# A change to a kernel

A Trainium2 kernel in raw Bass. Each change is traced through the code before it is run; then its result is given, and at the end why.

## The inputs

From the reference program:

~~~python
D_MODEL = 2048
BATCH = 1
SEQ = 256
DEPTH = 2
N_A_LAYERS = DEPTH // 2
N_B_LAYERS = DEPTH - N_A_LAYERS
POOL_WINDOWS = (2, 4, 8, 16)
N_POOL_GROUPS = len(POOL_WINDOWS)
POOL_GROUP_DIM = D_MODEL // N_POOL_GROUPS
HEAD_DIM = 128
N_HEADS = D_MODEL // HEAD_DIM
Q_BLOCK = 128
N_GROUPS = 4
EXPERTS_PER_GROUP = 4
N_EXPERTS = N_GROUPS * EXPERTS_PER_GROUP
TOP_K_IN_GROUP = 2
D_FF_EXPERT = D_MODEL // 4
EPS = 1e-6
kernel_name = "hybrid_pool_stickbreak_hmoe"
_drawn_inputs = setup_inputs
def setup_inputs(seed: int = 0) -> dict:
    key = jax.random.key(seed)
    ks = jax.random.split(key, 20)
    f32 = jnp.float32
    D, C, HD, F = D_MODEL, POOL_GROUP_DIM, HEAD_DIM, D_FF_EXPERT
    def nrm(k, shape, fan_in):
        return jax.random.normal(k, shape, f32) * fan_in ** -0.5
    def gain(k, shape):
        return 1.0 + 0.05 * jax.random.normal(k, shape, f32)
    return {
        "x": jax.random.normal(ks[0], (BATCH, SEQ, D), f32),
        "norm_mix": gain(ks[1], (DEPTH, D)),
        "norm_ffn": gain(ks[2], (DEPTH, D)),
        "pool_w": nrm(ks[3], (N_A_LAYERS, N_POOL_GROUPS, C, C), C),
        "pool_scale": gain(ks[4], (N_A_LAYERS, D)),
        "kv_norm": gain(ks[5], (D,)),
        "w_kv": nrm(ks[6], (D, 2 * D), D),
        "k_norm": gain(ks[7], (HD,)),
        "w_q": nrm(ks[8], (N_B_LAYERS, D, D), D),
        "q_norm": gain(ks[9], (N_B_LAYERS, HD)),
        "w_o": nrm(ks[10], (N_B_LAYERS, D, D), D),
        "moe_w_grp": nrm(ks[11], (DEPTH, D, N_GROUPS), D),
        "moe_b_grp": 0.01 * jax.random.normal(ks[12], (DEPTH, N_GROUPS), f32),
        "moe_w_rt": nrm(ks[13], (DEPTH, N_GROUPS, D, EXPERTS_PER_GROUP), D),
        "moe_b_rt": 0.01 * jax.random.normal(ks[14], (DEPTH, N_GROUPS, EXPERTS_PER_GROUP), f32),
        "moe_w_gate": nrm(ks[15], (DEPTH, N_EXPERTS, D, F), D),
        "moe_w_up": nrm(ks[16], (DEPTH, N_EXPERTS, D, F), D),
        "moe_w_down": nrm(ks[17], (DEPTH, N_EXPERTS, F, D), F),
    }
def setup_inputs(seed=0):
    import zlib
    import numpy as np
    out = dict(_drawn_inputs(seed))
    spreads = {}
    factors = {'k_norm': 3.891, 'q_norm': 3.918, 'moe_b_grp': 5.177, 'moe_b_rt': 4.401}
    for name, (base, spread) in spreads.items():
        noise = np.random.default_rng([zlib.crc32(name.encode()), seed]).standard_normal(out[name].shape)
        drawn = base * np.exp(spread * noise) if base else spread * noise
        out[name] = __import__('jax').numpy.asarray(drawn.astype(out[name].dtype))
    for name, factor in factors.items():
        out[name] = (out[name] * factor).astype(out[name].dtype)
    return out
~~~

## The kernel

This version passes the check below. Parts that the changes do not touch are left out, as marked.

~~~python
from contextlib import ExitStack
import numpy as np
import concourse.bass as bass
from concourse import mybir
F32 = mybir.dt.float32
BF16 = mybir.dt.bfloat16
I32 = mybir.dt.int32
ALU = mybir.AluOpType
ACT = mybir.ActivationFunctionType
AX_X = mybir.AxisListType.X
P = 128
SEQ = 256
D = 2048
NT = SEQ // P
KD = D // P
NG = 4
# ... lines 17 to 19 left out
NH = D // HD
HG = NH // NG
# ... lines 22 to 25 left out
CAP = 64
# ... lines 27 to 29 left out
SLOTS = 12
# ... lines 31 to 53 left out
EPS = 1e-6
BIG = 1e30
F32R = mybir.dt.float32r
ZC = SEQ + P
C_ID, C_TRI, C_IOTA = 0, 128, 256
C_TIE = C_IOTA + CAP
C_STACK = C_TIE + 16
C_EARLY = C_STACK + 20
C_NSUF, C_NONE, C_ADD = C_EARLY, C_EARLY + 128, C_EARLY + 256
C_END = C_ADD + ZC
REACH = 16
BAND = P + REACH + P
V_MIX, V_Q, V_KV, V_FFN, V_HEAD, V_END = 0, 16, 32, 48, 80, 82
def constant_table():
    c = np.zeros((P, C_END), np.float32)
# ... lines 69 to 71 left out
    c[:, C_NSUF:C_NSUF + P] = -(row >= col).astype(np.float32)
    c[:, C_NONE:C_NONE + P] = -1.0
    seen = (row < col).astype(np.float32)
    c[:, C_ADD:C_ADD + ZC] = (np.concatenate([seen, np.ones((P, P), np.float32), seen], 1) - 1.0) * BIG
    c[:, C_IOTA:C_IOTA + CAP] = np.arange(1, CAP + 1)
    c[:, C_TIE:C_TIE + 16] = [-2.0 ** -126 if j < e else 0.0 for e in range(4) for j in range(4)]
    c[:, C_STACK:C_STACK + 20] = row % 32 == np.arange(20)
    return c
def band_table():
    src, dst = np.arange(SEQ)[:, None], np.arange(SEQ)[None, :]
# ... lines 82 to 86 left out
def build(nc, x, norm_mix, norm_ffn, pool_w, pool_scale, kv_norm, w_kv, k_norm, w_q, q_norm, w_o,
          w_grp, b_grp, w_rt, b_rt, w_gate, w_up, w_down, table, bands, out):
    with ExitStack() as ctx:
        def sb(name, shape, dt=F32):
            return ctx.enter_context(nc.sbuf_tensor(name, shape, dt))
        def sem(name):
# ... lines 93 to 99 stand in the diff
        w_route = sb("w_route", [P, 2 * KD * 20 + 12])
        ssq_part = sb("ssq_part", [P, NT, NBLK])
        ssq = sb("ssq", [P, NT])
        rs = sb("rs", [P, NT])
# ... lines 104 to 106 left out
        half = sb("half", [P, NT * HG])
        head_ssq = sb("head_ssq", [P, NT, HG])
        head_rs = sb("head_rs", [P, NT, HG])
# ... lines 110 to 114 left out
        KB = 1024
        ARENA = -(-nc.sbuf_base // 32) * 32
        sb("arena", [P, 102 * KB // 4])
        def at(offset, name, shape, dt=F32):
            return nc.alloc_sbuf_tensor_at(name, shape, dt, offset=ARENA + offset)
        xs = at(0, "xs", [P, 2, KD, SEQ], F32R)
# ... lines 121 to 133 left out
        xr = at(56 * KB, "xr", [P, 8, SEQ])
        xr_all = at(56 * KB, "xr_all", [P, KD, SEQ])
        parts = at(72 * KB, "parts", [P, 3, NT, D], BF16)
        rest = at(96 * KB, "rest", [P, NT, BLK])
        junk = at(100 * KB, "junk", [P, BLK], BF16)
        oT = at(56 * KB, "oT", [P, NH, SEQ])
        kT = at(72 * KB, "kT", [P, HG, SEQ])
# ... lines 141 to 148 stand in the diff
        y_hi = at(0, "y_hi", [P, NBLK, BLK], F32R)
        xg = at(8 * KB, "xg", [P, 2, KD, CAP])
        silu_g = at(16 * KB, "silu_g", [CAP, FF])
# ... lines 152 to 154 left out
        logitsT = at(24 * KB, "logitsT", [P, SEQ])
        putT = at(25 * KB, "putT", [P, SEQ], F32R)
# ... lines 157 to 179 left out
        last_putT = at(98 * KB, "last_putT", [P, SEQ], F32R)
        ident = const[:, C_ID:C_ID + P]
        tri = const[:, C_TRI:C_TRI + P]
        iota = const[:, C_IOTA:C_IOTA + CAP]
        tie = const[:, C_TIE:C_TIE + 16].rearrange("p (e j) -> p e j", e=4)
        ps = ctx.enter_context(nc.psum_tensor("ps", [P, 8, 512], F32))
# ... lines 186 to 197 left out
        late_loaded = sem("late_loaded")
# ... lines 199 to 252 left out
        head_normed = sem("head_normed")
        heads_turned = sem("heads_turned")
        heads_out = sem("heads_out")
        z_done = sem("z_done")
# ... lines 257 to 262 stand in the diff
        o_done = sem("o_done")
        o_out = sem("o_out")
        stored = sem("stored")
        START_MOE = [NG, NG + MOE_SLOTS + NG * SLOTS + NBLK * 4]
# ... lines 267 to 328 left out
        BAND_BANKS = (0, 1, 2, 3, 0, 1, 6, 7)
# ... lines 330 to 337 left out
        PUT_BANKS = ((4, 5), (2, 3), (4, 5), (6, 7))
        X_BANKS = (2, 3, 0, 1, 2, 3, 6, 7)
        LAST_DOWN = (16, 20)
        HALF = BLK // 2
# ... lines 342 to 347 stand in the diff
        def rest_tiles(t):
            return rest[:, t].rearrange("q (j p) -> q j p", j=8)
        def resid_tiles(t, c):
            return resid[:, t, c * BLK:(c + 1) * BLK].rearrange("q (p j) -> q j p", j=8)
# ... lines 352 to 357 left out
        def _(sp):
            def load(n, src, dst=None, i=0, per=0):
                if n >= SLOTS:
                    before, value = when_read(n - SLOTS)
                    sp.wait_ge(before, value + i * per * (2 if before is unit_lo else 1))
                sp.dma_start(four(n) if dst is None else dst, src).then_inc(slot_loaded[n % SLOTS], 16)
# ... lines 364 to 376 left out
            def moe(l):
                n0 = START_MOE[l]
                for m in ISSUE_ORDER[l] + list(range(FIRST, AHEAD)):
                    e, part = m // SLOTS, m % SLOTS
                    if m in EXTRA_OF:
# ... lines 382 to 395 left out
                        sp.dma_start(row.rearrange("p (k c) -> p k c", k=4) if part < 8 else row,
                                     expert_load(l, e, part)).then_inc(extra_loaded[j], 16)
                    else:
                        n = n0 + RING_OF[m]
                        load(n, expert_load(l, e, part), ring_view(n, part))
# ... lines 401 to 427 left out
                count = sp.value_load(flags[0:1, l:l + 1], min_val=0, max_val=SEQ)
# ... lines 429 to 444 left out
            sp.dma_start(const[:, 0:C_EARLY], table[:, 0:C_EARLY]).then_inc(table_loaded, 16)
# ... lines 446 to 466 left out
            sp.dma_start(const[:, C_EARLY:C_END], table[:, C_EARLY:C_END]).then_inc(late_loaded, 16)
# ... lines 468 to 483 left out
        def _(pool):
# ... lines 485 to 487 left out
            def left(l, c):
# ... lines 489 to 492 left out
                nc.gpsimd.tensor_tensor(rest_tiles(1), resid_tiles(1, c), resid_top(1, c),
                                        ALU.subtract).then_inc(rest_done[1], 1)
            def third(l, c, t):
                pool.wait_ge(rest_done[t], NBLK * l + c + 1)
                nc.gpsimd.tensor_tensor(in_tiles(2, t, c), rest_tiles(t), rest_top(t),
                                        ALU.subtract).then_inc(lo_done[t], 1)
# ... lines 499 to 531 left out
        def _(act):
# ... lines 533 to 535 left out
            def unit(u, n, h, gain=None, used=True, i=0, per_u=0, per_n=0):
# ... lines 537 to 540 left out
                if gain is None:
                    nc.scalar.activation(dst, four(n)[:, 2 * h:2 * h + 2, :], ACT.Copy).then_inc(unit_hi, 1)
# ... lines 543 to 553 left out
            def first(l, c, t):
                act.wait_ge(resid_added, (0, ADD_O)[l] + 2 * c + t + 1)
                nc.scalar.activation(in_tiles(0, t, c), resid_top(t, c), ACT.Copy).then_inc(hi_done, 1)
# ... lines 557 to 561 left out
            def router_rows(l, c):
                act.wait_ge(turned, TURN_ROUTE[l] + 2 * c + 1)
                nc.scalar.activation(xr[:, 4 * (c % 2):4 * (c % 2) + 2, :],
                                     ps[:, turn_bank(l, c), :].rearrange("p (k t) -> p k t", k=2),
                                     ACT.Copy).then_inc(xr_act, 1)
            def logits_out(l):
                act.wait_ge(route_mm, 4 * l + 1)
                nc.scalar.activation(logitsT[:, :], ps[:, 6, 0:SEQ], ACT.Copy).then_inc(hidT_done, 1)
            def second(l, c, t):
                act.wait_ge(rest_done[t], NBLK * l + c + 1)
                nc.scalar.activation(in_tiles(1, t, c), rest_top(t), ACT.Copy).then_inc(mid_done[t], 1)
            def moe(l, between=None):
# ... lines 574 to 579 left out
                def expert_in(i, b):
# ... lines 581 to 585 left out
                    nc.scalar.activation(hidT[:, b], ps[:, 1 - b, 0:KF * CAP].rearrange("p (k s) -> p k s", k=KF),
                                         ACT.Copy).then_inc(hidT_done, 1)
                def y_out(b, c, y):
                    h = c % 2
                    nc.scalar.activation(y[CAP * b:CAP * b + CAP, c, :], ps[CAP * h:CAP * h + CAP, 2 + c // 2, :],
                                         ACT.Copy).then_inc(y_hi_done, 1)
                def pair(i):
                    for b in range(2):
                        expert_in(i, b)
                        if b == 0:
                            nc.scalar.activation(putT[:, :], ps[:, 1, SEQ:2 * SEQ], ACT.Copy).then_inc(putT_done, 1)
# ... lines 597 to 601 left out
                def last_pairs(between=None):
                    pair(NPAIR - 2)
                    for b in range(2):
# ... lines 605 to 609 left out
                        nc.scalar.activation(hidT[:, b], ps[:, 0, 0:KF * CAP].rearrange("p (k s) -> p k s", k=KF),
                                             ACT.Copy).then_inc(hidT_done, 1)
                        if b == 0:
                            nc.scalar.activation(last_putT[:, :], ps[:, 0, SEQ:2 * SEQ], ACT.Copy).then_inc(putT_done, 1)
# ... lines 614 to 616 left out
                    def last_y(c):
                        act.wait_ge(slot_read, n0 + SLOTS * LAST + 8 + c + 1)
                        for h in range(2):
                            nc.scalar.activation(last_y_hi[CAP:2 * CAP, c, h * HALF:(h + 1) * HALF],
                                                 last_y_ps(c, h), ACT.Copy).then_inc(y_hi_done, 1)
                    for c in range(NBLK):
                        last_y(c)
                    if between is not None:
                        between()
                    act.wait_ge(mix_done, 8 * NPAIR * (l + 1) - 1)
                    nc.scalar.activation(resid[:, 0, 3 * BLK:], ps[:, PUT_BANKS[3][0], :], ACT.Copy).then_inc(row0_added, 1)
                act.wait_ge(route_dve, 3 * (l + 1))
                count = act.value_load(flags[0:1, l:l + 1], min_val=0, max_val=SEQ)
                with act.If(count > CAP):
                    last_pairs()
                    with act.Fori(0, EXP) as e:
                        for t in range(NT):
# ... lines 634 to 637 left out
                            nc.scalar.activation(o_hidT[:, :, :], ps[:, 2, :].rearrange("p (k s) -> p k s", k=KF),
                                                 ACT.Copy).then_inc(over[l]["hidT"], 1)
                    act.wait_ge(over[l]["added"], 4 * NT * EXP)
                    if between is not None:
# ... lines 642 to 653 left out
            def pooled_hi(b):
                act.wait_ge(turned, b + 1)
                for k in range(2):
                    last = nc.scalar.activation(xs[:, 0, 2 * b + k, :], ps[:, BAND_BANKS[b], k * SEQ:(k + 1) * SEQ], ACT.Copy,
# ... lines 658 to 685 left out
            first(0, 2, 0)
# ... lines 687 to 693 left out
            first(0, 2, 1)
            first(0, 3, 0)
            first(0, 3, 1)
# ... lines 697 to 703 left out
            def projected(g, kind):
                for t in range(NT):
# ... lines 706 to 709 left out
                    dst = vrow[:, t, :] if kind == 2 else raw[:, t].rearrange("p h d -> p (h d)")
                    nc.scalar.activation(dst, ps[:, 4 + t, :], ACT.Copy, scale=rs[:, t:t + 1]).then_inc(proj_out, 1)
            def heads(g, kind):
                for t in range(NT):
                    act.wait_ge(heads_turned, 4 * g + 2 * kind + t + 1)
                    nc.scalar.activation((kT, qT)[kind][:, :, t * P:(t + 1) * P],
                                         ps[:, 6 + t, :].rearrange("p (h q) -> p h q", h=HG),
# ... lines 717 to 730 stand in the diff
                nc.scalar.activation(junk_att[:, :], resid[:, t, :], ACT.Square,
                                     accum_out=ssq[:, t:t + 1]).then_inc(ssq_done, 1)
            def group(g, i, first=False, last=False):
                G = g + i
                def units(*js):
                    for j in js:
                        att_unit(g, j, True, i)
                if first:
                    square_rows(0)
                else:
                    units(2)
                    exp_terms(G - 1)
                    units(3)
                    log_terms(G - 1)
# ... lines 745 to 751 stand in the diff
                units(10, 11)
                if not first:
                    weights(G - 1)
                units(12, 13)
                heads(G, 0)
                units(14, 15, 16, 17)
                projected(G, 1)
                units(18, 19, 20, 21)
                heads(G, 1)
                units(22, 23)
# ... lines 762 to 764 left out
                else:
                    units(24, 25)
                projected(G, 2)
            def o_unit(j):
                unit(UNIT_O + j, START_O + j // 2, j % 2)
            def turned_hi(b):
                act.wait_ge(turned, TURN_ATT + b + 1)
                nc.scalar.activation(xs[:, 0, 2 * b:2 * b + 2, :],
                                     ps[:, X_BANKS[b], :].rearrange("p (k t) -> p k t", k=2),
                                     ACT.Copy).then_inc(xs_hi, 1)
# ... lines 775 to 788 left out
            group(0, 0, first=True)
# ... lines 790 to 792 left out
            def o_chunk(c):
                if c == 0:
                    act.wait_ge(unit_used, UNIT_O)
                if c < 3:
                    act.wait_ge(o_out, 2 * c + 2)
                    nc.scalar.activation(xs[:, 0, 4 * c:4 * c + 4, :], oT[:, 4 * c:4 * c + 4, :],
                                         ACT.Copy).then_inc(xs_hi, 1)
                else:
                    for b in range(2):
                        act.wait_ge(o_done, 2 * c + b + 1)
                        nc.scalar.activation(xs[:, 0, 12 + 2 * b:14 + 2 * b, :].rearrange("p h t -> p (h t)"), ps[:, 6 + b, :],
                                             ACT.Copy).then_inc(xs_hi, 1)
# ... lines 805 to 835 left out
            first(1, 3, 0)
            logits_out(1)
            first(1, 3, 1)
# ... lines 839 to 842 left out
        def _(dve):
# ... lines 844 to 848 left out
            def per_feature(gain, n, width):
                return gain.unsqueeze(2).to_broadcast([P, n, width])
            def unit(u, n, h, gain=None, i=0, per_u=0):
# ... lines 852 to 854 left out
                if gain is None:
                    nc.vector.tensor_tensor(ws[:, b, 1], src, ws[:, b, 0].bitcast(F32), ALU.subtract).then_inc(unit_lo, 1)
# ... lines 857 to 862 left out
            def left(l, c, t):
# ... lines 864 to 867 left out
                nc.vector.tensor_tensor(rest_tiles(t), resid_tiles(t, c), resid_top(t, c),
                                        ALU.subtract).then_inc(rest_done[t], 1)
            def third(l, c):
                dve.wait_ge(rest_done[0], NBLK * l + c + 1)
                nc.vector.tensor_tensor(in_tiles(2, 0, c), rest_tiles(0), rest_top(0),
                                        ALU.subtract).then_inc(lo_done[0], 1)
# ... lines 874 to 877 left out
            def mean_square(n, whole):
# ... lines 879 to 881 left out
                nc.vector.tensor_scalar(ssq[:, :], ssq[:, :], 1.0 / D, EPS, ALU.mult, ALU.add).then_inc(ms_done, 1)
            def moe(l, between=None):
# ... lines 884 to 907 left out
                nc.vector.scalar_tensor_tensor(out=member[:, :, :].rearrange("p t (g e) -> p t g e", g=NG),
                                               in0=place[:, :, 1:5, :], scalar=1.5, in1=wide(GROUP, NG),
                                               op0=ALU.is_lt, op1=ALU.mult).then_inc(member_done, 1)
                step(nc.vector.tensor_reduce(TOP1, LOGITS, AX_X, ALU.max))
                nc.vector.tensor_tensor(GROUP_EXP, LOGITS[:, :, 0, :], TOP1[:, :, 0:1].to_broadcast([P, NT, 4]),
                                        ALU.subtract).then_inc(route_dve, 1)
# ... lines 914 to 925 left out
                def scales_out(n, b, rows):
                    dve.wait_ge(scales_gathered, n)
                    nc.vector.tensor_reduce(slot_scale[:, b, :], rows.rearrange("p (a s) -> p a s", a=2),
                                            AX_X, ALU.add).then_inc(slot_scale_done, 1)
                def tokens_half(n, b, h):
                    dve.wait_ge(gathered, 2 * n + h - 1)
                    nc.vector.tensor_tensor(
                        xg[:, b, 8 * h:8 * h + 8, :], ps[:, 6 + h, :].rearrange("p (k s) -> p k s", k=8),
                        per_feature(ffn_gain[:, l, 8 * h:8 * h + 8], 8, CAP), ALU.mult).then_inc(xg_done, 1)
                def tokens_quarter(q):
# ... lines 936 to 940 left out
                    nc.vector.tensor_tensor(
                        xg[:, 0, 4 * q:4 * q + 4, :], ps[:, 6 + q % 2, at:at + 4 * CAP].rearrange("p (k s) -> p k s", k=4),
                        per_feature(ffn_gain[:, l, 4 * q:4 * q + 4], 4, CAP), ALU.mult).then_inc(
# ... lines 944 to 955 left out
                nc.vector.tensor_tensor(DIFF, TOP2, TOP1, ALU.subtract).then_inc(route_dve, 1)
# ... lines 957 to 992 left out
                def add_rows(i):
                    for m in range(8):
# ... lines 995 to 997 left out
                        nc.vector.tensor_tensor(rb, rb, ps[:, 4 + t, :], ALU.add).then_inc(resid_added, 1)
                def pair(i, before=None):
                    if before is not None:
                        add_rows(before)
                    for b in range(2):
                        dve.wait_ge(silu_done, EXP * l + 2 * i + b + 1)
                        nc.vector.scalar_tensor_tensor(out=hid[:, :], in0=ps[CAP:2 * CAP, b, :],
                                                       scalar=slot_scale[:, b, 1:2], in1=silu_g[:, :],
                                                       op0=ALU.mult, op1=ALU.mult).then_inc(hid_done, 1)
# ... lines 1007 to 1011 left out
                        for c in range(NBLK):
                            h = c % 2
                            dve.wait_ge(y_hi_done, NBLK * ((EXP + 1) * l + 2 * i + b) + c + 1)
                            nc.vector.tensor_tensor(y_lo[c][CAP * b:CAP * b + CAP, :], ps[CAP * h:CAP * h + CAP, 2 + c // 2, :],
                                                    y_hi[CAP * b:CAP * b + CAP, c, :].bitcast(F32),
                                                    ALU.subtract).then_inc(y_lo_done, 1)
                def last_pairs(between=None):
# ... lines 1019 to 1021 left out
                    for b in range(2):
# ... lines 1023 to 1025 left out
                        nc.vector.scalar_tensor_tensor(out=hid[:, :], in0=ps[CAP:2 * CAP, b, :],
                                                       scalar=slot_scale[:, b, 1:2], in1=silu_g[:, :],
                                                       op0=ALU.mult, op1=ALU.mult).then_inc(hid_done, 1)
                        if b == 0:
                            tokens_out(G0 + LAST + 1, 1)
                    for c in range(NBLK):
                        h = c % 2
                        dve.wait_ge(y_hi_done, NBLK * ((EXP + 1) * l + LAST - 1) + c + 1)
                        nc.vector.tensor_tensor(last_y_lo[0:CAP, c, :], ps[CAP * h:CAP * h + CAP, 2 + c // 2, :],
                                                last_y_hi[0:CAP, c, :].bitcast(F32), ALU.subtract).then_inc(y_lo_done, 1)
                    def last_y(c):
                        for h in range(2):
                            cols = slice(h * HALF, (h + 1) * HALF)
                            dve.wait_ge(y_hi_done, NBLK * ((EXP + 1) * l + LAST) + 2 * c + h + 1)
                            nc.vector.tensor_tensor(last_y_lo[CAP:2 * CAP, c, cols], last_y_ps(c, h),
                                                    last_y_hi[CAP:2 * CAP, c, cols].bitcast(F32),
                                                    ALU.subtract).then_inc(y_lo_done, 1)
                    def last_add(c, t):
                        dve.wait_ge(mix_done, 8 * NPAIR * l + 8 * i + 2 * c + t + 1)
                        rb = resid[:, t, c * BLK:(c + 1) * BLK]
                        nc.vector.tensor_tensor(rb, rb, ps[:, PUT_BANKS[c][t], :], ALU.add).then_inc(resid_added, 2 if c == 3 else 1)
# ... lines 1047 to 1064 left out
                with dve.If(most_count > CAP):
# ... lines 1066 to 1068 left out
                    for n in range(4 * NT):
                        t, k = n // 4, 4 * (n % 4)
                        dve.wait_ge(over[l]["rows"], n + 1)
                        nc.vector.tensor_tensor(xr_all[:, k:k + 4, t * P:(t + 1) * P],
                                                ps[:, n, :].rearrange("p (k s) -> p k s", k=4),
                                                per_feature(ffn_gain[:, l, k:k + 4], 4, P),
                                                ALU.mult).then_inc(over[l]["xr"], 1)
                    with dve.Fori(0, EXP) as e:
                        for t in range(NT):
                            dve.wait_ge(over[l]["silu"], NT * e + t + 1)
                            nc.vector.scalar_tensor_tensor(out=o_hid[:, :], in0=ps[:, 1, :], scalar=rs[:, t:t + 1],
                                                           in1=o_silu[:, :], op0=ALU.mult,
                                                           op1=ALU.mult).then_inc(over[l]["hid"], 1)
                            dve.wait_ge(over[l]["down"], NT * e + t + 1)
                            for c in range(NBLK):
                                rb = resid[:, t, c * BLK:(c + 1) * BLK]
                                nc.vector.scalar_tensor_tensor(
                                    out=rb, in0=ps[:, 4 + c, :], scalar=over_gate[:, t, bass.ds(e, 1)],
                                    in1=rb, op0=ALU.mult, op1=ALU.add).then_inc(over[l]["added"], 1)
# ... lines 1088 to 1101 left out
            def pooled_lo(b):
                dve.wait_ge(xs_hi, b + 1)
                for k in range(2):
                    last = nc.vector.scalar_tensor_tensor(
                        out=xs[:, 1, 2 * b + k, :], in0=ps[:, BAND_BANKS[b], k * SEQ:(k + 1) * SEQ],
                        scalar=vecs[:, V_MIX + 2 * b + k:V_MIX + 2 * b + k + 1],
                        in1=xs[:, 0, 2 * b + k, :].bitcast(F32), op0=ALU.mult, op1=ALU.subtract)
                last.then_inc(xs_lo, 1)
            def route_weights():
                dve.wait_ge(vec_turned, 2)
                for l in range(2):
                    nc.vector.tensor_tensor(
                        w_route[:, 320 * l:320 * l + 320].rearrange("p (k r e) -> p k r e", r=5, e=4),
                        ps[:, 6 + l, 0:320].rearrange("p (e r k) -> p k r e", e=4, r=5),
                        vecs[:, V_FFN + KD * l:V_FFN + KD * l + KD].unsqueeze(2).unsqueeze(3).to_broadcast([P, KD, 5, 4]),
                        ALU.mult).then_inc(vec_done, 1)
# ... lines 1118 to 1120 left out
            def mixed_in(g, t):
# ... lines 1122 to 1127 left out
                nc.vector.tensor_tensor(mixed, mixed, scale_rows[g], ALU.mult).then_inc(mixed_done, 1)
                rb = resid[:, t, g * BLK:(g + 1) * BLK]
                dve.wait_ge(mixed_done, 2 * g + t + 1)
                nc.vector.tensor_tensor(rb, rb, mixed, ALU.add).then_inc(resid_added, 1)
# ... lines 1132 to 1140 left out
            nc.vector.tensor_scalar(vecs[:, V_END - 1:V_END], vecs[:, V_END - 1:V_END], HD ** -0.5, None, ALU.mult)
# ... lines 1142 to 1186 left out
            def head_squares(g, kind):
                for t in range(NT):
                    dve.wait_ge(proj_out, 6 * g + 2 * kind + t + 1)
                    nc.vector.tensor_tensor(squares[:, :, :], raw[:, t], raw[:, t], ALU.mult).then_inc(sq_done, 1)
                    dve.wait_ge(sq_done, 8 * g + 4 * kind + 2 * t + 1)
                    nc.vector.tensor_reduce(head_ssq[:, t, :], squares[:, :, :], AX_X, ALU.add).then_inc(sq_done, 1)
                    dve.wait_ge(sq_done, 8 * g + 4 * kind + 2 * t + 2)
                nc.vector.tensor_scalar(head_ssq[:, :, :], head_ssq[:, :, :], 1.0 / HD, EPS,
                                        ALU.mult, ALU.add).then_inc(head_sums, 1)
            def head_scale(g, kind):
                dve.wait_ge(head_rs_done, 2 * g + kind + 1)
                nc.vector.tensor_tensor(raw[:, :, :, :], raw[:, :, :, :],
                                        head_rs[:, :, :].unsqueeze(3).to_broadcast([P, NT, HG, HD]),
# ... lines 1200 to 1218 stand in the diff
                    dve.wait_ge(o_done, 2 * g + b + 1)
                    nc.vector.tensor_copy(oT[:, bass.ds(HG * g + 2 * b, 2), :],
                                          ps[:, 6 + b, :].rearrange("p (h q) -> p h q", h=2)).then_inc(o_out, 1)
            def group(g, i, first=False, last=False):
                G = g + i
                def units(*js):
                    for j in js:
                        att_unit(g, j, i)
                if not first:
                    units(2, 3)
                    softplus(G - 1)
                units(4, 5)
                if first:
# ... lines 1232 to 1238 stand in the diff
                units(11)
                if not first:
                    shift(G - 1)
                units(12, 13, 14, 15, 16, 17)
                if not first:
                    outputs(G - 1)
                head_squares(G, 1)
                units(18)
                head_scale(G, 1)
                units(19, 20, 21, 22, 23)
# ... lines 1249 to 1251 left out
                else:
                    units(24, 25)
            def o_unit(j):
                unit(UNIT_O + j, START_O + j // 2, j % 2)
            def turned_lo(b):
                dve.wait_ge(xs_hi, 8 + b + 1)
                nc.vector.tensor_tensor(xs[:, 1, 2 * b:2 * b + 2, :],
                                        ps[:, X_BANKS[b], :].rearrange("p (k t) -> p k t", k=2),
                                        xs[:, 0, 2 * b:2 * b + 2, :].bitcast(F32), ALU.subtract).then_inc(xs_lo, 1)
# ... lines 1261 to 1274 left out
            group(0, 0, first=True)
# ... lines 1276 to 1278 left out
            def o_chunk(c):
                if c < 3:
                    dve.wait_ge(xs_hi, 16 + c + 1)
                    nc.vector.tensor_tensor(xs[:, 1, 4 * c:4 * c + 4, :], oT[:, 4 * c:4 * c + 4, :],
                                            xs[:, 0, 4 * c:4 * c + 4, :].bitcast(F32), ALU.subtract).then_inc(xs_lo, 1)
                else:
                    for b in range(2):
                        k = 12 + 2 * b
                        dve.wait_ge(xs_hi, 16 + c + b + 1)
                        nc.vector.tensor_tensor(xs[:, 1, k:k + 2, :].rearrange("p h t -> p (h t)"), ps[:, 6 + b, :],
                                                xs[:, 0, k:k + 2, :].rearrange("p h t -> p (h t)").bitcast(F32),
                                                ALU.subtract).then_inc(xs_lo, 1)
# ... lines 1291 to 1303 left out
            for c in range(NBLK):
# ... lines 1305 to 1307 left out
                for t in range(NT):
# ... lines 1309 to 1313 left out
                    nc.vector.tensor_tensor(rb, rb, ps[:, 4 + t, :], ALU.add).then_inc(resid_added, 1)
# ... lines 1315 to 1330 left out
        def _(pe):
            mm = nc.tensor.matmul
            def unit(u, tiles, first, last_unit, free=None, i=0, per_u=0, bank=4):
                pe.wait_ge(unit_lo, u + 1 + i * per_u)
                b = u % UNIT_BUFS
                for t in range(NT):
                    if first and free is not None:
# ... lines 1338 to 1381 left out
            def moe(l, between=None):
# ... lines 1383 to 1395 left out
                mm(ps[:, 7, 80:96], before, member[:, 1, :], start=False, stop=True).then_inc(route_mm, 1)
                mm(ps[:, 5, 0:EXP], every, member[:, 0, :], start=True, stop=False)
                mm(ps[:, 5, 0:EXP], every, member[:, 1, :], start=False, stop=True).then_inc(route_mm, 1)
# ... lines 1399 to 1413 left out
                def gather_quarter(q):
                    bank, at = 6 + q % 2, (q // 2) * 4 * CAP
# ... lines 1416 to 1434 left out
                def loaded(i, b, m, loop=None):
# ... lines 1436 to 1443 left out
                    else:
                        first = i if loop is None else loop
# ... lines 1446 to 1462 left out
                def put_rows(i, m):
# ... lines 1464 to 1468 left out
                    mm(ps[:, 4 + t, :], putT[:, t * P:(t + 1) * P], y_lo[c], start=False, stop=True).then_inc(mix_done, 1)
# ... lines 1470 to 1614 left out
                def overflow():
# ... lines 1616 to 1628 left out
                    with pe.Fori(0, EXP) as e:
                        pe.wait_ge(o["loaded"], 16 * SLOTS * e + 16 * SLOTS)
                        for t in range(NT):
# ... lines 1632 to 1641 left out
                            for c in range(NBLK):
                                for k in range(KF):
                                    last = mm(ps[:, 4 + c, :], o_hidT[:, k, :], slot(8 + k)[:, c * BLK:(c + 1) * BLK],
# ... lines 1645 to 1647 left out
                    if between is not None:
# ... lines 1649 to 1659 left out
            def bands_in(b):
                pe.wait_ge(band_done, b // 2 + 1)
                bank = BAND_BANKS[b]
                for k in (2 * b, 2 * b + 1):
                    c = (k % 2) * SEQ
                    mm(ps[:, bank, c:c + P + REACH], resid[:, 0, k * P:(k + 1) * P], band_s[:, b // 2, 0:P + REACH],
                       start=True, stop=False, skip_group_check=True)
                    last = mm(ps[:, bank, c + P:c + SEQ], resid[:, 1, k * P:(k + 1) * P], band_s[:, b // 2, P + REACH:BAND],
                              start=False, stop=True, skip_group_check=True)
                last.then_inc(turned, 1)
            def route_weights():
                pe.wait_ge(route_loaded, ROUTES)
                for l in range(2):
                    rows = route_rows[:, l, :].rearrange("r (p e) -> r e p", e=4)
                    for e in range(4):
                        nc.tensor.transpose(ps[:, 6 + l, 80 * e:80 * e + 80], rows[:, e, :], const[0:80, C_ID:C_ID + 80])
                gains = gain_rows[:, :].rearrange("r (p j) -> r j p", j=8)
                for j in range(8):
                    nc.tensor.transpose(ps[:, 6, 320 + 4 * j:324 + 4 * j], gains[:, j, :], const[0:4, C_ID:C_ID + 4])
                mm(ps[:, 7, 320:360], one_row[:, :], bias_row[:, :, :].rearrange("a l e -> a (l e)"),
                   start=True, stop=True).then_inc(vec_turned, 1)
            def pool_units(g):
# ... lines 1682 to 1685 left out
                unit(2 * g, (4 * g, 4 * g + 1), True, False, read, bank=MIX_BANKS[g % 2])
                unit(2 * g + 1, (4 * g + 2, 4 * g + 3), False, True, bank=MIX_BANKS[g % 2])
# ... lines 1688 to 1690 left out
            nc.tensor.transpose(ps[:, 4, 0:V_END], vec_rows[0:V_END, :], const[0:V_END, C_ID:C_ID + V_END]).then_inc(vec_turned, 1)
# ... lines 1692 to 1715 left out
            def turn_pair(b):
# ... lines 1717 to 1721 left out
                for k in (2 * b, 2 * b + 1):
                    for t in range(NT):
                        c = (k % 2) * SEQ + t * P
# ... lines 1725 to 1727 left out
            def att_unit(g, j, i=0, first=False):
                kind = j // 8
                def evacuated(t):
                    if not first:
                        pe.wait_ge(proj_out, 6 * (g + i) + 2 * kind + t - 1)
                if first:
# ... lines 1734 to 1736 left out
            def turn_heads(g, kind):
                pe.wait_ge(head_normed, 2 * g + kind + 1)
                for t in range(NT):
                    for h in range(HG):
                        last = nc.tensor.transpose(ps[:, 6 + t, h * P:(h + 1) * P], raw[:, t, h, :], ident)
                    last.then_inc(heads_turned, 1)
# ... lines 1743 to 1768 stand in the diff
            def group(g, i, first):
                G = g + i
                if not first:
                    scores(G - 1)
                for j in range(8):
                    if first:
# ... lines 1775 to 1779 left out
                    att_unit(g, j, i, first)
                if not first:
                    suffix_sums(G - 1)
                for j in range(8, 12):
                    att_unit(g, j, i)
                turn_heads(G, 0)
                for j in range(12, 16):
                    att_unit(g, j, i)
                pe.wait_ge(heads_out, 4 * G + 2)
                if not first:
                    mix_values(G - 1)
                for j in range(16, 20):
                    att_unit(g, j, i)
                if not first:
                    pe.wait_ge(o_out, 2 * G)
                turn_heads(G, 1)
# ... lines 1796 to 1806 left out
                        pe.wait_ge(resid_added, ADD_O + 2 * (j // 8 - 1) + t + 1)
                if j < 8 and j % 2 == 0 or j == 7:
                    pe.wait_ge(xs_lo, 16 + j // 2 + 1 + j % 2)
                unit(UNIT_O + j, (2 * (j % 8), 2 * (j % 8) + 1), j % 8 == 0, j % 8 == 7, free)
# ... lines 1811 to 1817 stand in the diff
            pe.wait_ge(proj_out, 6 * NG)
            mix_values(NG - 1)
            o_unit(6)
            o_unit(7)
            for c in range(1, NBLK):
# ... lines 1823 to 1829 stand in the diff
                route_block(1, c - 1)
            turn_block(1, NBLK - 1)
            moe(1)
_INS = ["x", "norm_mix", "norm_ffn", "pool_w", "pool_scale", "kv_norm", "w_kv", "k_norm", "w_q", "q_norm", "w_o",
        "moe_w_grp", "moe_b_grp", "moe_w_rt", "moe_b_rt", "moe_w_gate", "moe_w_up", "moe_w_down"]
def kernel(**inputs):
# ... lines 1836 to 1844 left out
    out = nc.dram_tensor("out_rows", (1, SEQ, D), F32, kind="ExternalOutput").ap()
# ... lines 1846 to 1848 left out
~~~

## The check

Each version is built for the chip and then run in the instruction-level simulator with its race detector on. The run must end, and the outputs must be finite and agree with the reference within bounds. A version can fail by a data race, a semaphore race, a deadlock, NaN or inf, wrong values, a read of memory that it has not written, or a refusal by the build. The simulator fills memory that was never written with NaN and refuses most reads of bytes that still belong to an earlier tile. The race detector takes semaphore waits and drains, with what follows from them, as order. Queue order serves between TensorE's matmuls and transposes, except in the row-tile case below; on another engine it does not order a compute instruction's write after an earlier compute instruction's read, whatever the distance. It also counts as data races, when nothing orders them, two engines on one PSUM bank and 32-partition quadrant, reads included; two matmuls from different row tiles of one tiling mode into one bank and quadrant; and two Pool instructions in which different Q7 cores both read or both write the same 16 partitions, the cores being counted from each operand's start partition. A wait on an engine's compute instruction covers its earlier compute instructions. Most reads of SBUF or PSUM bytes last written under another tensor's name are refused, padding included.

## Change 1, to the kernel above

~~~diff
--- before.py
+++ after.py
@@ -93,7 +93,9 @@
             return ctx.enter_context(nc.semaphore(name))
         ring = sb("ring", [P, SLOTS, 2048])
         resid = sb("resid", [P, NT, D])
+        CONST = nc.sbuf_base
         const = sb("const", [P, C_END])
+        suffix_r = nc.alloc_sbuf_tensor_at("suffix_r", [P, 2, P], F32R, offset=CONST + 4 * C_NSUF)
         vecs = sb("vecs", [P, V_END])
         ffn_gain = sb("ffn_gain", [P, 2, KD])
         bias = sb("bias", [P, 2, 20])
@@ -141,8 +143,10 @@
         qT = at(76 * KB, "qT", [P, HG, SEQ])
         vrow = at(80 * KB, "vrow", [P, NT, HG * HD])
         raw = at(84 * KB, "raw", [P, NT, HG, HD])
-        lnk = at(88 * KB, "lnk", [P, HG, ZC])
-        soft = at(94 * KB, "soft", [P, HG, ZC])
+        lnk = at(88 * KB, "lnk", [P, 3, 4 * P])
+        soft = at(94 * KB, "soft", [P, 3, 4 * P])
+        soft_hi = at(88 * KB, "soft_hi", [P, 3, 4 * P], F32R)
+        soft_lo = at(94 * KB, "soft_lo", [P, 3, 4 * P], F32R)
         att = soft
         squares = at(100 * KB, "squares", [P, HG, HD])
         junk_att = at(88 * KB, "junk_att", [P, D])
@@ -257,6 +261,9 @@
         act_step = sem("act_step")
         ln_done = sem("ln_done")
         soft_done = sem("soft_done")
+        suffix_done = sem("suffix_done")
+        soft_hi_done = sem("soft_hi_done")
+        soft_lo_done = sem("soft_lo_done")
         cum_done = sem("cum_done")
         shift_done = sem("shift_done")
         att_done = sem("att_done")
@@ -342,6 +349,14 @@
         LAST = EXP - 1
         def last_y_ps(c, h):
             return ps[CAP * h:CAP * h + CAP, 1, 0:HALF] if c % 2 == 0 else ps[CAP * h:CAP * h + CAP, 0, HALF:2 * HALF]
+        def first_keys(z, h):
+            return z[:, h // 2, (h % 2) * SEQ:(h % 2) * SEQ + SEQ]
+        def last_keys(z, h):
+            return z[:, 2, h * P:h * P + P]
+        def all_first_keys(z):
+            return z[:, 0:2, :].rearrange("p b (h c) -> p (b h) c", h=2)
+        def all_last_keys(z):
+            return z[:, 2, :].rearrange("p (h c) -> p h c", h=HG)
         def in_tiles(s, t, c):
             half = parts[:, s, t, c // 2 * 1024:(c // 2 + 1) * 1024].rearrange("q (j p) -> q j p", j=8)
             return half[:, :, 64 * (c % 2):64 * (c % 2) + 64]
@@ -717,14 +732,17 @@
                                          ACT.Copy, scale=vecs[:, V_HEAD + kind:V_HEAD + kind + 1]).then_inc(heads_out, 1)
             def exp_terms(g):
                 act.wait_ge(z_done, g + 1)
-                nc.scalar.activation(lnk[:, :, :], ps[:, 0:HG, 0:ZC], ACT.Abs).then_inc(act_step, 1)
+                nc.scalar.activation(lnk[:, :, :], ps[:, 0:3, :], ACT.Abs).then_inc(act_step, 1)
                 act.wait_ge(act_step, 2 * g + 1)
                 nc.scalar.activation(lnk[:, :, :], lnk[:, :, :], ACT.Exp, scale=-1.0).then_inc(act_step, 1)
             def log_terms(g):
                 act.wait_ge(act_step, 2 * g + 2)
                 nc.scalar.activation(lnk[:, :, :], lnk[:, :, :], ACT.Ln, bias=1.0).then_inc(ln_done, 1)
+            def rounded(g):
+                act.wait_ge(soft_done, 3 * g + 3)
+                nc.scalar.activation(soft_hi[:, :, :], soft[:, :, :], ACT.Copy).then_inc(soft_hi_done, 1)
             def weights(g):
-                act.wait_ge(shift_done, g + 1)
+                act.wait_ge(shift_done, 2 * g + 2)
                 nc.scalar.activation(att[:, :, :], lnk[:, :, :], ACT.Exp).then_inc(att_done, 1)
             def square_rows(t):
                 act.wait_ge(ssq_done, SSQ[1] + t)
@@ -745,7 +763,13 @@
                 units(4, 5)
                 if first:
                     square_rows(1)
-                units(6, 7, 8, 9)
+                    act.wait_ge(late_loaded, 16)
+                    nc.scalar.activation(suffix_r[:, :, :], const[:, C_NSUF:C_NSUF + 2 * P].rearrange("p (a c) -> p a c", a=2),
+                                         ACT.Copy).then_inc(suffix_done, 1)
+                units(6)
+                if not first:
+                    rounded(G - 1)
+                units(7, 8, 9)
                 if first:
                     act.wait_ge(rs_done, 3)
                 projected(G, 0)
@@ -1200,19 +1224,26 @@
                                         ALU.mult).then_inc(head_normed, 1)
             def softplus(g):
                 dve.wait_ge(ln_done, g + 1)
-                nc.vector.scalar_tensor_tensor(out=soft[:, :, :], in0=ps[:, 0:HG, 0:ZC], scalar=0.0, in1=lnk[:, :, :],
+                nc.vector.scalar_tensor_tensor(out=soft[:, :, :], in0=ps[:, 0:3, :], scalar=0.0, in1=lnk[:, :, :],
                                                op0=ALU.max, op1=ALU.add).then_inc(soft_done, 1)
             def masked(g):
                 dve.wait_ge(late_loaded, 16)
-                dve.wait_ge(soft_done, 2 * g + 1)
-                nc.vector.scalar_tensor_tensor(out=soft[:, :, :],
-                                               in0=const[:, C_ADD:C_ADD + ZC].unsqueeze(1).to_broadcast([P, HG, ZC]),
-                                               scalar=0.0, in1=soft[:, :, :], op0=ALU.is_ge,
-                                               op1=ALU.mult).then_inc(soft_done, 1)
+                dve.wait_ge(soft_done, 3 * g + 1)
+                seen = const[:, C_ADD:C_ADD + P].unsqueeze(1).to_broadcast([P, HG, P])
+                for part in (all_first_keys(soft)[:, :, 0:P], all_last_keys(soft)):
+                    nc.vector.scalar_tensor_tensor(out=part, in0=seen, scalar=0.0, in1=part, op0=ALU.is_ge,
+                                                   op1=ALU.mult).then_inc(soft_done, 1)
+            def remainder(g):
+                dve.wait_ge(soft_hi_done, g + 1)
+                nc.vector.tensor_tensor(soft_lo[:, :, :], soft[:, :, :], soft_hi[:, :, :].bitcast(F32),
+                                        ALU.subtract).then_inc(soft_lo_done, 1)
             def shift(g):
                 dve.wait_ge(cum_done, g + 1)
-                nc.vector.tensor_tensor(lnk[:, :, :], ps[:, 0:HG, 0:ZC],
-                                        const[:, C_ADD:C_ADD + ZC].unsqueeze(1).to_broadcast([P, HG, ZC]),
+                nc.vector.tensor_tensor(all_first_keys(lnk), all_first_keys(ps),
+                                        const[:, C_ADD:C_ADD + SEQ].unsqueeze(1).to_broadcast([P, HG, SEQ]),
+                                        ALU.add).then_inc(shift_done, 1)
+                nc.vector.tensor_tensor(all_last_keys(lnk), all_last_keys(ps),
+                                        const[:, C_ADD:C_ADD + P].unsqueeze(1).to_broadcast([P, HG, P]),
                                         ALU.add).then_inc(shift_done, 1)
             def outputs(g):
                 for b in range(2):
@@ -1232,7 +1263,10 @@
                     mean_square(2, True)
                 else:
                     masked(G - 1)
-                units(6, 7, 8, 9)
+                units(6, 7)
+                if not first:
+                    remainder(G - 1)
+                units(8, 9)
                 head_squares(G, 0)
                 units(10)
                 head_scale(G, 0)
@@ -1743,26 +1777,34 @@
             def scores(g):
                 pe.wait_ge(heads_out, 4 * g + 4)
                 for h in range(HG):
-                    mm(ps[:, h, 0:SEQ], kT[:, h, 0:P], qT[:, h, :], start=True, stop=False, skip_group_check=True)
-                    last = mm(ps[:, h, SEQ:ZC], kT[:, h, P:SEQ], qT[:, h, P:SEQ], start=False, stop=True,
+                    mm(first_keys(ps, h), kT[:, h, 0:P], qT[:, h, :], start=True, stop=False, skip_group_check=True)
+                    last = mm(last_keys(ps, h), kT[:, h, P:SEQ], qT[:, h, P:SEQ], start=True, stop=False,
                               skip_group_check=True)
                 last.then_inc(z_done, 1)
-            def suffix_sums(g):
-                pe.wait_ge(late_loaded, 16)
-                pe.wait_ge(soft_done, 2 * g + 2)
-                for h in range(HG):
-                    mm(ps[:, h, 0:ZC], const[:, C_NSUF:C_NSUF + P], soft[:, h, :], start=False, stop=False,
-                       skip_group_check=True)
-                    last = mm(ps[:, h, P:SEQ], const[:, C_NONE:C_NONE + P], soft[:, h, SEQ:ZC], start=False, stop=True,
-                              skip_group_check=True)
+            def suffix_sums(g, split=True):
+                if split:
+                    pe.wait_ge(suffix_done, 1)
+                    pe.wait_ge(soft_lo_done, g + 1)
+                else:
+                    pe.wait_ge(soft_done, 3 * g + 3)
+                parts_of = (soft_hi, soft_lo) if split else (soft,)
+                weights_of = suffix_r if split else const[:, C_NSUF:C_NSUF + 2 * P].rearrange("p (a c) -> p a c", a=2)
+                for bank in range(3):
+                    for part in parts_of:
+                        mm(ps[:, bank, :], weights_of[:, 0, :], part[:, bank, :], start=False, stop=False, skip_group_check=True)
+                for bank in range(2):
+                    for part in parts_of:
+                        last = mm(ps[:, bank, :].rearrange("p (h c) -> p h c", h=2)[:, :, P:SEQ], weights_of[:, 1, :],
+                                  part[:, 2, bank * SEQ:bank * SEQ + SEQ], start=False, stop=part is parts_of[-1],
+                                  skip_group_check=True)
                 last.then_inc(cum_done, 1)
             def mix_values(g):
                 pe.wait_ge(att_done, g + 1)
                 for h in range(HG):
                     c = (h % 2) * SEQ
-                    mm(ps[:, 6 + h // 2, c:c + SEQ], vrow[:, 0, h * P:(h + 1) * P], att[:, h, 0:SEQ], start=True,
+                    mm(ps[:, 6 + h // 2, c:c + SEQ], vrow[:, 0, h * P:(h + 1) * P], first_keys(att, h), start=True,
                        stop=False)
-                    last = mm(ps[:, 6 + h // 2, c + P:c + SEQ], vrow[:, 1, h * P:(h + 1) * P], att[:, h, SEQ:ZC],
+                    last = mm(ps[:, 6 + h // 2, c + P:c + SEQ], vrow[:, 1, h * P:(h + 1) * P], last_keys(att, h),
                               start=False, stop=True)
                     if h % 2:
                         last.then_inc(o_done, 1)
@@ -1811,7 +1853,7 @@
             scores(NG - 1)
             for j in range(4):
                 o_unit(j)
-            suffix_sums(NG - 1)
+            suffix_sums(NG - 1, split=False)
             o_unit(4)
             o_unit(5)
             pe.wait_ge(heads_out, 4 * NG)
@@ -1823,7 +1865,7 @@
                 for j in range(4):
                     o_unit(8 * c + j)
                 if c == 1:
-                    pe.wait_ge(shift_done, NG)
+                    pe.wait_ge(shift_done, 2 * NG)
                 turn_block(1, c - 1)
                 for j in range(4, 8):
                     o_unit(8 * c + j)
~~~

### Trace

1. Hunks in order.
   - `suffix_r` [P,2,P] F32R is placed at `CONST + 4 * C_NSUF`, inside `const`.
   - `lnk` and `soft` go from [P,4,384] to [P,3,512]; `soft_hi` is put on lnk's bytes (88 KB) and `soft_lo` on soft's (94 KB).
   - Three semaphores are added: `suffix_done`, `soft_hi_done`, `soft_lo_done`.
   - Helper views: first keys of head h in bank h//2, columns (h%2)*256; last keys in bank 2, columns 128h.
   - ScalarE: the exp terms read banks 0-2, `rounded` is new, `weights` waits for 2g+2, and group 0 writes `suffix_r`.
   - VectorE: `softplus` is reshaped, `masked` makes two writes, `remainder` is new, `shift` makes two writes.
   - TensorE: `scores`, `suffix_sums` (split or not) and `mix_values` use the new layout. The last group calls `split=False`, and the wait before `turn_block` becomes 2*NG.

2. Sizes. Old: 4*384*4 = 6144 bytes. New: 3*512*4 = 6144 bytes. `soft` ends at 100 KB, where `squares` starts, so nothing grows in the arena. `suffix_r` is 2*128*4 = 1024 bytes from column C_NSUF = C_EARLY, and ends exactly at column C_EARLY+256 = C_ADD. It covers NSUF and NONE and leaves the mask alone. `ring` (12*8192 bytes) and `resid` (16384 bytes) are multiples of 32, so an alignment gap between CONST and `const` would need some earlier odd-sized allocation; none is visible.

3. Softplus and mask counts. `softplus` adds 1 and `masked` adds 2, so soft_done is 3 per group. For g=0, masked waits 1 and rounded waits 3. For g=1 they wait 4 and 6. For g=3 masked waits 10, and the unsplit sums wait 12. The two masked parts are disjoint: columns 0:128 of each 256 in banks 0-1, and all of bank 2. Columns 128:256 of the first keys need no mask, since every query of tile 1 sees every key of tile 0. The counts agree.

4. Overlay hazards. Does `rounded` overwrite lnk before VectorE has read it? Its wait on soft_done 3g+3 covers softplus, the reader of lnk. `remainder` writes soft_lo over soft in place; the ScalarE read of soft is covered by `dve.wait_ge(soft_hi_done, g + 1)`. `shift` then writes lnk over soft_hi: cum_done covers the TensorE reads, and TensorE had waited for soft_lo_done g+1, so the remainder read is ordered too. `weights` writes att (= soft) after 2g+2 shifts, which lie behind cum_done. Softplus of the next group is behind z_done, and scores(G) comes after mix_values(G-1) on TensorE. These close.

5. Deadlock. For G=1, ScalarE issues unit 6, then waits in `rounded`. VectorE runs masked right after units 4 and 5, before unit 6, so it needs nothing later from ScalarE. VectorE then does 6 and 7; ScalarE unit 7 follows rounded. `remainder` precedes VectorE unit 8, and TensorE needs soft_lo_done only after unit 7. No cycle is visible; the body of `unit` is left out. The final wait on shift_done for 2*NG = 8 equals 4 groups times 2.

6. Operand legality. Both operands of the split matmuls are F32R, each written by an engine into an F32R tensor. Each matmul has 512 or 256 columns in one bank. The second kind has an output [P,2,128] and a flat moving operand of 256 columns: equal counts. The unsplit form uses F32 on both sides. `shift` reads one PSUM tensor and one SBUF tensor, which is allowed. Nothing here shows a refusal.

7. PSUM written-bits in `scores`. Head 0: `mm(first_keys(ps, h), ..., start=True, stop=False` writes bank 0 columns 0:256 and sets their bits. Head 1 also has start=True and writes bank 0 columns 256:512. By the Trainium skill's PSUM page, such a matmul clears the bits of the whole 2 KiB bank in the quadrants written, keeping the data. So head 0's bits are clear while its z stays readable; exp_terms and softplus still see correct scores. Bank 1 does the same to head 2. In bank 2, heads 0, 1 and 2 lose their bits, and only head 3 (columns 384:512) keeps them.

8. Does suffix_sums restore this? Its first matmul on bank 0 has start=False. Where bits are clear (columns 0:256) it overwrites z with the hi part of the sum; where set it adds. The lo part then adds in both. `shift` therefore passes -sum instead of z - sum for first keys of heads 0 and 2 and for last keys of heads 0, 1 and 2. The weights become exp of a wrong logit: finite, yet far off. The old code kept one head per bank, and its second matmul used start=False. This is a wrong-value fault in every group, and it shows only when outputs are compared.

9. Who last wrote the operands of the unsplit sums? The DMA writes `const[:, C_EARLY:C_END]`, after which ScalarE in group 0 executes `nc.scalar.activation(suffix_r[:, :, :], const[:, C_NSUF:C_NSUF + 2 * P]...`. That reads const while the DMA is its last writer, which is fine, and is ordered by late_loaded. From then on those 1024 bytes per partition belong to `suffix_r`. Groups 0 to 2 read them as suffix_r after suffix_done 1, which is fine.

10. Group 3 calls `suffix_sums(NG - 1, split=False)`, whose weights are `const[:, C_NSUF:C_NSUF + 2 * P]`. Does anything rewrite them as const in between? The printed DMAs load each part of const once, and no printed line restores it. So the read names const while the bytes were last written as suffix_r. The values (-1 and 0) would survive the rounding, but the check refuses a read of bytes last written under another tensor's name. This read lies on the only path through the last group.

11. The other aliases at that point: the last softplus and masked write `soft`, and it is read as soft; `lnk` is written by shift and read as lnk; `att` is the same object as soft. `mix_values` reads the same columns that weights wrote. No second naming fault is found.

12. Weighing. Two faults stand. The start flags of scores spoil the logits from group 0 on, silently. The const read in the unsplit suffix sums is refused during the run, on every schedule, before any output can be compared. The forecast is that the run stops there with a read of bytes belonging to `suffix_r`; without that refusal, the values would be wrong.

Verdict before the run: it reads memory that it has not written, or goes out of bounds (chance of passing: 3 in 100).

### Result

The version was refused by the build.

~~~text
AssertionError: SBUF tensor suffix_r_49 offset=117264 not aligned to 32
  line 1888, in kernel: build(nc, *args, out)
  line 98, in build: suffix_r = nc.alloc_sbuf_tensor_at("suffix_r", [P, 2, P], F32R, offset=CONST + 4 * C_NSUF)
~~~

## Trying a fix

The build refuses `suffix_r` because its offset 117264 is not a multiple of 32: 117264 = 32*3664 + 16. The line is `offset=CONST + 4 * C_NSUF`. C_NSUF equals C_EARLY = 256 + 64 + 16 + 20 = 356, and 4*356 = 1424 leaves 16, while CONST = 115840 is aligned. Step 2 weighed only the gap before `const`. A repair can bring the column to a multiple of eight without parting the overlay from NSUF and NONE; moving C_EARLY to C_STACK + 24 shifts table and loads together. Steps 7, 8 and 10 name two faults behind this one, mended too: only the first score matmul of each bank keeps its start flag, and the unsplit sums read `suffix_r` through a F32 bitcast. No other printed placement is misaligned.

~~~diff
--- before.py
+++ after.py
@@ -59,5 +59,5 @@
 C_TIE = C_IOTA + CAP
 C_STACK = C_TIE + 16
-C_EARLY = C_STACK + 20
+C_EARLY = C_STACK + 24
 C_NSUF, C_NONE, C_ADD = C_EARLY, C_EARLY + 128, C_EARLY + 256
 C_END = C_ADD + ZC
@@ -1778,6 +1778,6 @@
                 pe.wait_ge(heads_out, 4 * g + 4)
                 for h in range(HG):
-                    mm(first_keys(ps, h), kT[:, h, 0:P], qT[:, h, :], start=True, stop=False, skip_group_check=True)
-                    last = mm(last_keys(ps, h), kT[:, h, P:SEQ], qT[:, h, P:SEQ], start=True, stop=False,
+                    mm(first_keys(ps, h), kT[:, h, 0:P], qT[:, h, :], start=h % 2 == 0, stop=False, skip_group_check=True)
+                    last = mm(last_keys(ps, h), kT[:, h, P:SEQ], qT[:, h, P:SEQ], start=h == 0, stop=False,
                               skip_group_check=True)
                 last.then_inc(z_done, 1)
@@ -1789,5 +1789,5 @@
                     pe.wait_ge(soft_done, 3 * g + 3)
                 parts_of = (soft_hi, soft_lo) if split else (soft,)
-                weights_of = suffix_r if split else const[:, C_NSUF:C_NSUF + 2 * P].rearrange("p (a c) -> p a c", a=2)
+                weights_of = suffix_r if split else suffix_r[:, :, :].bitcast(F32)
                 for bank in range(3):
                     for part in parts_of:
~~~

C_NSUF becomes 360, so the offset is 115840 + 1440 = 117280 = 32*3665. `const` grows from 3984 to 4000 bytes, and the four new columns are zeros that the first DMA loads. Cleared bits let the later heads overwrite, then the sums add to every score. The bitcast keeps -1 and 0 exact. The risks are a width written out in a left-out line, the build's view of the [P,2,128] output, and reads of banks left with stop=False. Chance of passing: 77 in 100.

The patched version passed the check.

The run confirms the three mends together: the placement builds, and the outputs agree with the reference. It does not prove the start-flag hunk or the bitcast alone, and the patched version was not run on a chip. The patch cures the fault for the check and gives up no part of the change; it costs four table columns, whose zeros rest partly on left-out lines of `constant_table`.

## Why change 1 failed

The rule comes from the message: `alloc_sbuf_tensor_at`, as called here, refuses an offset that is not a multiple of 32 bytes. Before the change the NSUF and NONE columns were only slices of `const`, and every printed placed tensor lay a whole number of KB past the rounded ARENA, so the odd column start met no such rule. The assertion fires at the allocation, before the build reaches `scores` or the suffix sums, so neither fault traced there could show in that run.

On a chip. The build refuses this version, so no program exists and nothing reaches a chip.

The trace in hindsight. Step 2 went wrong. It places `suffix_r` "from column C_NSUF = C_EARLY", checks its extent and overlap, and looks at alignment only for the base of `const`. It never takes the column offset modulo 32. Step 6 then concludes "Nothing here shows a refusal" after looking at operands only, and step 12 ranks a run-time refusal first.

The printed `ARENA = -(-nc.sbuf_base // 32) * 32`, with the printed arena offsets all whole KB, pointed to a 32-byte requirement for placed tensors; `CONST + 4 * C_NSUF` had no such rounding.

Steps 7 and 8 fit the PSUM page, and step 10 follows from the stated check. The failing version never ran, so neither fault was seen; the patched version mends both, and no run tested it without those hunks.

To carry over. When a change places a tensor at a computed byte offset, work out base plus offset modulo 32, here from the column constants, besides checking extent and overlap.
